# A change to a kernel

A Trainium2 kernel in Tile. Each change is traced through the code before it is run; then its result is given, and at the end why.

## The inputs

From the reference program:

~~~python
D_MODEL = 1024
BATCH = 1
SEQ = 512
DEPTH = 2
GRID_W = 64
CTX_LEN = 256
N_MIXERS = 2
N_MOD = 9
D_FF = 2816
GMLP_D_FF = 6 * D_MODEL
GMLP_HALF = GMLP_D_FF // 2
CHUNK = 128
GMLP_GROUPS = 8
HEAD_DIM = 128
N_HEADS = D_MODEL // HEAD_DIM
N_KV_HEADS = 2
Q_DIM = N_HEADS * HEAD_DIM
KV_DIM = N_KV_HEADS * HEAD_DIM
ROPE_THETA = 10000.0
Q_BLOCK = 128
LN_EPS = 1e-5
RMS_EPS = 1e-6
ALPHA = (2.0 * DEPTH) ** 0.25
BETA = (8.0 * DEPTH) ** -0.25
N_A = (DEPTH + 1) // 2
N_B = DEPTH // 2
kernel_name = "hybrid_gmlp_gqa_macaron_deepnorm_dit"
_drawn_inputs = setup_inputs
def setup_inputs(seed: int = 0) -> dict:
    key = jax.random.key(seed)
    ks = jax.random.split(key, 20)
    f32 = jnp.float32
    nrm = lambda k, shape, s: jax.random.normal(k, shape, f32) * s
    return {
        "x": nrm(ks[0], (BATCH, SEQ, D_MODEL), 1.0),
        "c": nrm(ks[1], (BATCH, D_MODEL), 1.0),
        "ctx": nrm(ks[2], (BATCH, CTX_LEN, D_MODEL), 1.0),
        "c_ctx": nrm(ks[3], (D_MODEL,), 1.0),
        "w_mod": nrm(ks[4], (DEPTH, D_MODEL, N_MOD * D_MODEL), D_MODEL ** -0.5),
        "b_mod": nrm(ks[5], (DEPTH, N_MOD * D_MODEL), 0.02),
        "ln_g": 1.0 + nrm(ks[6], (DEPTH, 3, D_MODEL), 0.02),
        "ln_b": nrm(ks[7], (DEPTH, 3, D_MODEL), 0.02),
        "ffn_w_in": nrm(ks[8], (DEPTH, 2, D_MODEL, 2 * D_FF), D_MODEL ** -0.5),
        "ffn_w_out": nrm(ks[9], (DEPTH, 2, D_FF, D_MODEL), BETA * D_FF ** -0.5),
        "gmlp_w_in": nrm(ks[10], (N_A, D_MODEL, GMLP_D_FF), D_MODEL ** -0.5),
        "gmlp_ln_g": 1.0 + nrm(ks[11], (N_A, GMLP_HALF), 0.02),
        "gmlp_ln_b": nrm(ks[12], (N_A, GMLP_HALF), 0.02),
        "gmlp_w_s": nrm(ks[13], (N_A, GMLP_GROUPS, CHUNK, CHUNK), CHUNK ** -0.5),
        "gmlp_b_s": 1.0 + nrm(ks[14], (N_A, GMLP_GROUPS, CHUNK), 0.02),
        "gmlp_w_out": nrm(ks[15], (N_A, GMLP_HALF, D_MODEL), BETA * GMLP_HALF ** -0.5),
        "attn_w_qkv": nrm(ks[16], (N_B, D_MODEL, Q_DIM + 2 * KV_DIM), D_MODEL ** -0.5),
        "attn_q_norm": 1.0 + nrm(ks[17], (N_B, HEAD_DIM), 0.02),
        "attn_k_norm": 1.0 + nrm(ks[18], (N_B, HEAD_DIM), 0.02),
        "attn_w_o": nrm(ks[19], (N_B, Q_DIM, D_MODEL), BETA * Q_DIM ** -0.5),
    }
def setup_inputs(seed=0):
    import zlib
    import numpy as np
    out = dict(_drawn_inputs(seed))
    spreads = {}
    factors = {'ctx': 6.167,
     'b_mod': 3.42,
     'gmlp_ln_g': 8.0,
     'gmlp_ln_b': 8.0,
     'gmlp_b_s': 8.0,
     'attn_q_norm': 8.0,
     'attn_k_norm': 8.0}
    for name, (base, spread) in spreads.items():
        noise = np.random.default_rng([zlib.crc32(name.encode()), seed]).standard_normal(out[name].shape)
        drawn = base * np.exp(spread * noise) if base else spread * noise
        out[name] = __import__('jax').numpy.asarray(drawn.astype(out[name].dtype))
    for name, factor in factors.items():
        out[name] = (out[name] * factor).astype(out[name].dtype)
    return out
~~~

## The kernel

This version passes the check below. Parts that the changes do not touch are left out, as marked.

~~~python
# ... lines 1 to 7 stand in the diff
AF = mybir.ActivationFunctionType
ALU = mybir.AluOpType
AX = mybir.AxisListType
P = 128
D = 1024
KD = D // P
LAT = 512
CTX = 256
NB_LAT = LAT // P
NB_CTX = CTX // P
NB = NB_LAT + NB_CTX
TOK = LAT + CTX
DEPTH = 2
N_MOD = 9
D_FF = 2816
GMLP_HALF = 3072
GMLP_CH = GMLP_HALF // P
GMLP_GROUPS = 8
HEAD_DIM = 128
N_HEADS = 8
N_KV = 2
GRID_W = 64
ALPHA = (2.0 * DEPTH) ** 0.25
LN_EPS = 1e-5
Z_EPS = LN_EPS / ALPHA**2
RMS_EPS = 1e-6
FF = D_FF // P
W_BUFS = 8
RAW_BUFS = 6
# ... lines 37 to 42 stand in the diff
OPENED = 6
KEPT, READ_BACK = 4, 10
KEPT_LAT, READ_BACK_LAT = 12, 9
AHEAD = 3
CLOSE, CLOSE_LAT = 6, 8
HALF = 3
HT = HALF * P
MOD_PLAN = [
    [(0, 2), (0, 3), (0, 4)],
    [(0, 5), (0, 6), (0, 7), (0, 8), (1, 0), (1, 1)],
    [(1, 5), (1, 2), (1, 3)],
    [(1, 6), (1, 4), (1, 7)],
    [],
    [(1, 8)],
]
class Pinned:
    def __init__(self, tc, engine):
        self.tc, self.engine = tc, engine
    def __getattr__(self, name):
        f = getattr(self.engine, name)
        def call(*args, **kwargs):
            return self.tc.keep_in_program_order(f(*args, **kwargs))
        return call
class Backbone:
    def __init__(self, tc, io):
        self.tc, self.nc, self.io = tc, tc.nc, io
        nc = tc.nc
        self.pe, self.dve, self.act = Pinned(tc, nc.tensor), nc.vector, nc.scalar
        self.sp, self.pool = Pinned(tc, nc.sync), Pinned(tc, nc.gpsimd)
    def run(self):
        tc = self.tc
        with (
            tc.tile_pool(name="const", bufs=1) as self.const,
            tc.tile_pool(name="main", bufs=1) as self.main,
            tc.tile_pool(name="small", bufs=2) as self.small,
            tc.tile_pool(name="dram", bufs=1, space=bass.MemoryType.DRAM) as self.dram,
        ):
            with ExitStack() as self.psum_stack:
                self.psum_layout(0)
                self.body()
    def psum_layout(self, pairs):
        self.psum_stack.close()
        pool = self.tc.tile_pool(name=f"psum{pairs}", bufs=8 - 2 * pairs, space=bass.MemoryType.PSUM)
        self.psum, self.pairs = self.psum_stack.enter_context(pool), pairs
    def bank(self):
        return self.psum.tile([P, 512], F32, tag="ps", name="ps")
    def pair(self):
        return self.psum.tile([P, 1024], F32, tag="pp", bufs=self.pairs, name="pp")
    def box(self, name, dt=F32R):
        return self.main.tile([P, 3072], dt, tag="box", bufs=9, name=name)
    def q(self, *shape):
        return self.main.tile([P, *shape], F32, tag="q", bufs=6, name="q")
    def sm(self, shape, name, bufs=4, dt=F32):
        if shape == [P]:
            name, bufs = "s512", 3
        return self.small.tile([P, *shape], dt, tag=name, name=name, bufs=bufs)
    def mm(self, out, lhsT, rhs, start, stop, **kw):
        self.pe.matmul(out, lhsT, rhs, start=start, stop=stop, **kw)
    def tp(self, out, in_):
        n = in_.shape[0]
        self.pe.transpose(out, in_, self.ident[0:n, 0:n])
    def split(self, hi, lo, src):
        i = self.act.copy(hi, src)
        self.dve.tensor_tensor(lo, src, hi.bitcast(F32), ALU.subtract)
        return i.ins
    def split_later(self, hi, lo, src, key=None):
        self.act.copy(hi, src)
        self.lows.append((key, lambda: self.dve.tensor_tensor(lo, src, hi.bitcast(F32), ALU.subtract)))
# ... lines 111 to 114 left out
    def slot(self, post, n=1, fills=0):
# ... lines 116 to 124 left out
    def rstd(self, var, n, mul=None, eps=LN_EPS):
        ve = self.sm([n], f"ve{n}")
        rs = self.sm([n], f"rs{n}", 8 if n == 4 else 4)
        if mul is None:
            self.dve.tensor_scalar(ve, var, eps, None, ALU.add)
        else:
            self.dve.tensor_scalar(ve, var, mul, eps, ALU.mult, ALU.add)
        self.last_rstd = self.nc.gpsimd.tensor_tensor(rs, ve, self.mhalf[:, 0:1].to_broadcast([P, n]), ALU.pow).ins
        return rs
    def weight_order(self):
        io = self.io
        jobs = []
        def ffn(l, s, strassen=True, kernel_start=False):
# ... lines 138 to 142 left out
            if strassen:
                jobs.append(("u", [cut(0, f, half) for f, half in start]))
            for f in range(FF):
                if strassen:
                    srcs = [cut(0, f, 0), cut(D_FF, f, 0), cut(D_FF, f, 1), cut(0, f, 1)]
                    jobs.append(("r" if f < OPENED else "s", srcs))
                else:
                    jobs.append(("u", [cut(o, f, half) for o in (0, D_FF) for half in range(2)]))
# ... lines 151 to 158 left out
        def out(wo, order, n):
            for x in range(0, len(order), n):
                jobs.append(("u", [piece(wo, f, half) for half in range(2) for f in order[x : x + n]]))
        def through(wo, n):
            for half, order in enumerate(Acts.orders(n, KEPT, READ_BACK)):
                jobs.append(("u", [piece(wo, f, half) for f in order]))
        wm = io["w_mod"][0].rearrange("(k p) f -> p k f", p=P)
        quarter = lambda q: [
            wm[:, 2 * j : 2 * j + 2, i * D + q * 256 : i * D + q * 256 + 256] for i in (1, 0) for j in range(4)
# ... lines 168 to 173 left out
        for cc in range(GMLP_HALF // 512):
            o = GMLP_HALF + cc * 512
            jobs.append(("u", [wi[k * P : k * P + P, o : o + 512] for k in range(KD)]))
        wi = wi.rearrange("(k p) f -> p k f", p=P)
        us = lambda j: [wi[:, 4 * half : 4 * half + 4, j * P : j * P + P] for half in range(2)]
        for j in range(GMLP_CH):
            jobs.append(("u", us(j)))
# ... lines 181 to 184 left out
        for o in (1024, 0, 512):
            jobs.append(("u", [wq[k * P : k * P + P, o : o + 512] for k in range(KD)]))
# ... lines 187 to 189 left out
        self.wsrc = [s for _, srcs in jobs for s in srcs]
        self.wraw, self.wready, self.wlive, self.raw_live, self.reserve = [], [], 0, 0, 0
        self.unit = self.units(jobs)
    def load_raw(self):
        while self.raw_live < RAW_BUFS and self.wsrc:
            src = self.wsrc.pop(0)
            raw = self.main.tile([P, 512], F32, tag="raw", bufs=RAW_BUFS, name="raw")
            dst = raw if len(src.shape) == 2 else raw[:, :].rearrange("p (a b) -> p a b", b=src.shape[2])
            self.sp.dma_start(dst, src)
            self.wraw.append(raw)
# ... lines 200 to 208 left out
    def unit_of(self, src):
        w = self.main.tile([P, 2, 512], F32R, tag="w", bufs=W_BUFS, name="w")
        self.split_later(w[:, 0], w[:, 1], src, w)
# ... lines 212 to 214 left out
    def units(self, jobs):
        dve = self.dve
        for kind, srcs in jobs:
            if kind == "u":
                for _ in srcs:
# ... lines 220 to 222 left out
                continue
            g1 = self.take()
            if kind == "s":
                yield self.unit_of(g1)
            u1, u2 = self.take(), self.take()
            s1, s2 = self.sums(), self.sums()
            dve.tensor_tensor(s1, u1, u2, ALU.add)
            dve.tensor_tensor(s2, s1, g1, ALU.subtract)
            yield self.unit_of(s2)
            dve.tensor_tensor(u1, g1, u1, ALU.subtract)
            w = self.unit_of(u1)
            self.drop(2)
            yield w
            yield self.unit_of(s1)
            g2 = self.take()
            if kind == "s":
                yield self.unit_of(g2)
            w = self.unit_of(u2)
            self.drop(1)
            yield w
            dve.tensor_tensor(s2, g2, s2, ALU.subtract)
            w = self.unit_of(s2)
            self.drop(1)
            yield w
    def pump(self, most=9):
        while self.wlive + self.reserve < W_BUFS and most:
            w = next(self.unit, None)
            if w is None:
                return
            self.wready.append(w)
            self.wlive += 1
            most -= 1
    def weights(self, n):
        while len(self.wready) < n:
            assert self.wlive + self.reserve < W_BUFS
            self.pump(1)
        out, self.wready = self.wready[:n], self.wready[n:]
        if any(key is w for key, _ in self.lows for w in out):
            self.flush()
        return out
    def release(self, n):
        self.wlive -= n
    def filler_raw(self):
        while len(self.mraw) < MRAW_BUFS and self.mseq:
            raw = self.main.tile([P, 512], F32, tag="mraw", bufs=MRAW_BUFS, name="mraw")
            self.sp.dma_start(raw, self.mseq.pop(0))
            self.mraw.append(raw)
    def next_raw(self):
        self.filler_raw()
        return self.mraw.pop(0)
    def zplace(self):
        return self.main.tile([P, 512], F32, tag="zraw", bufs=ZRAW_BUFS, name="zraw")
# ... lines 275 to 285 stand in the diff
                raw, dve = self.next_raw(), self.dve
                for c in range(nconds):
                    cs = self.cs[:, c * KD + k : c * KD + k + 1]
                    if k:
                        dve.scalar_tensor_tensor(accs[c], raw, cs, accs[c], ALU.mult, ALU.add)
                    else:
                        dve.tensor_scalar(accs[c], raw, cs, None, ALU.mult)
# ... lines 293 to 318 stand in the diff
        self.pending.append([n, f])
    def residual(self, prev, nblocks):
        for b in range(nblocks):
            self.sp.dma_start(self.z[b], self.zsrc[b])
        if prev is None:
            return
        for half in range(2):
            s = slice(half * 512, half * 512 + 512)
            rows = []
            for name in ("ln_g", "ln_b"):
                row = self.zplace()
                src = self.io[name][prev[0], prev[1], s].unsqueeze(0)
                self.sp.dma_start(row, src.to_broadcast([P, 512]))
                rows.append(row)
            for _ in range(1 if half else 3):
                yield
            for b in range(nblocks):
                z = self.z[b][:, s]
                self.dve.tensor_tensor(z, z, rows[0], ALU.mult)
                self.dve.tensor_tensor(z, z, rows[1], ALU.add)
                yield
    def residual_begin(self, prev, nblocks):
        self.zsum = [self.dram.tile([P, D], F32, name=f"zsum{b}") for b in range(nblocks)]
        self.z_begun = {(b, half) for b in range(nblocks) for half in range(2)}
        bias = self.io["ln_b"][prev[0], prev[1]].unsqueeze(0).to_broadcast([P, D])
        for b in range(nblocks):
            self.pool.dma_start(self.zsum[b], bias)
        self.zgain = [self.acc(), self.acc()]
        for half, gain in enumerate(self.zgain):
            src = self.io["ln_g"][prev[0], prev[1], half * 512 : half * 512 + 512]
            self.sp.dma_start(gain, src.unsqueeze(0).to_broadcast([P, 512]))
        self.zseq = [(b, half) for half in range(2) for b in range(nblocks)]
        self.zraw = []
        self.z_raw()
    def z_raw(self):
        while len(self.zraw) < ZRAW_BUFS - 1 and self.zseq:
            b, half = self.zseq.pop(0)
            raw = self.zplace()
            self.sp.dma_start(raw, self.zsrc[b][:, half * 512 : half * 512 + 512])
            self.zraw.append((b, half, raw))
    def residual_step(self):
        if self.zraw:
            b, half, raw = self.zraw.pop(0)
            self.z_raw()
            self.dve.tensor_tensor(raw, raw, self.zgain[half], ALU.mult)
            self.add_to_z(b, half, raw)
    def add_to_z(self, b, half, src):
        s = slice(half * 512, half * 512 + 512)
        op = ALU.add if (b, half) in self.z_begun else ALU.bypass
        self.z_begun.add((b, half))
        self.nc.gpsimd.dma_start(self.zsum[b][:, s], src, accum_op=op)
    def begin_sublayer(self, n):
        mods = [self.mod_unit(*m) for m in MOD_PLAN[n]]
        self.mseq += [
            self.io["w_mod"][l, k * P : k * P + P, i * D + half * 512 : i * D + half * 512 + 512]
            for l, i in MOD_PLAN[n]
            for half in range(2)
            for k in range(KD)
        ]
        if n == 0:
            mods.insert(0, self.vectors_rest())
        self.filler = (s for u in mods for s in u)
    def fill(self, n=1):
        for _ in range(n):
            with self.behind():
                for x in self.pending:
                    x[0] -= 1
                due = [x for x in self.pending if x[0] < 0]
                self.pending = [x for x in self.pending if x[0] >= 0]
                for _, f in due:
                    f()
                next(self.filler, None)
    @contextmanager
    def behind(self):
        with ExitStack() as stack:
            for i in (self.last_rstd, self.last_low):
                if i is not None:
                    stack.enter_context(self.tc.issue_after(i))
            yield
    def need(self, *units):
        for u in units:
            while u not in self.mod_done:
                self.fill()
    def load_gate(self, l, i, nblocks):
# ... lines 403 to 409 stand in the diff
        A = self.sm([2, KD], "modA", 2)
        B = self.sm([2, KD], "modB", 2)
        shift = self.modT[l][:, 0:nconds, i * KD : (i + 1) * KD]
        scale = self.modT[l][:, 0:nconds, (i + 1) * KD : (i + 2) * KD]
        a, b = A[:, 0:nconds], B[:, 0:nconds]
        dve.tensor_scalar(a, scale, 1.0, None, ALU.add)
        r = prev * KD
        bT = self.lnT[:, 1, r : r + KD].unsqueeze(1).to_broadcast([P, nconds, KD])
        gT = self.lnT[:, 0, r : r + KD].unsqueeze(1).to_broadcast([P, nconds, KD])
        dve.tensor_tensor(b, a, bT, ALU.mult)
        dve.tensor_tensor(b, b, shift, ALU.add)
        dve.tensor_tensor(a, a, gT, ALU.mult)
        self.A, self.B = A, B
    def new_h(self, kind, ntok=TOK):
        self.kind = kind
        if kind == "s":
            self.comb, self.made = {}, {"B11", "B21"}
            for name in ("B11", "B21"):
                self.new_comb(name)
            self.h32 = self.box("h32", F32)[:, :].rearrange("p (x k t) -> p x k t", x=2, k=4)
        else:
            self.h = [
                [self.box("h")[:, 0 : 4 * ntok].rearrange("p (k t) -> p k t", k=4) for _ in range(2)]
                for _ in range(2)
            ]
    def new_comb(self, name):
        self.comb[name] = self.box("comb")[:, :].rearrange("p (x k t) -> p x k t", x=2, k=4)
    def h_part(self, b, half):
        s = slice(b * P, b * P + P)
        if self.kind == "s":
            c = self.comb["B21" if half else "B11"]
            return c[:, 0, :, s], c[:, 1, :, s]
        return self.h[0][half][:, :, s], self.h[1][half][:, :, s]
    def hk(self, x, k):
        return self.h[x][k // 4][:, k % 4]
    def h_transposes(self, b, half):
        ps = self.bank()
        for kk in range(4):
            k = half * 4 + kk
            self.tp(ps[:, kk * P : kk * P + P], self.z[b][:, k * P : k * P + P])
        return ps
    def h_affine(self, b, half, ps, on_dve, h32):
        c = 0 if b < NB_LAT else 1
        for kk in range(4):
            k = half * 4 + kk
            s = slice(kk * P, kk * P + P)
            sc, bi = self.A[:, c, k : k + 1], self.B[:, c, k : k + 1]
            if on_dve:
                self.dve.tensor_scalar(h32[:, kk], ps[:, s], sc, bi, ALU.mult, ALU.add)
            else:
                self.act.activation(h32[:, kk], ps[:, s], AF.Identity, bias=bi, scale=sc)
    def h_modulate(self, *parts):
        out = []
        for b, half, ps, on_dve in parts:
# ... lines 464 to 468 left out
            out.append((*self.h_part(b, half), h32))
        lows = []
        for hi, lo, src in out:
            self.act.copy(hi, src)
            lows.append(
                lambda hi=hi, lo=lo, src=src: self.dve.tensor_tensor(lo, src, hi.bitcast(F32), ALU.subtract)
# ... lines 475 to 480 left out
    def combine(self):
        sub = lambda out, a, b: self.dve.tensor_tensor(out, a, b, ALU.subtract)
        cut = lambda t: t[:, :].rearrange("p (k t) -> p k t", t=P)
        at = lambda n: slice(n * P, n * P + P)
        part = lambda name, x, n: self.comb[name][:, x, :, at(n)]
        high = lambda name, n, src: self.act.copy(part(name, 0, n), src)
        def low(name, n, src):
            sub(part(name, 1, n), src, part(name, 0, n).bitcast(F32))
            if n == HALF - 1:
                self.made.add(name)
        h1, h2, t1, t4 = [], [], [], []
        for n in range(HALF):
            b = HALF + n
            banks = [self.h_transposes(b, half) for half in range(2)]
            h1.append(cut(self.z[b][:, 0:512]))
            h2.append(cut(self.z[b][:, 512:1024]))
# ... lines 497 to 501 left out
            t1.append(cut(self.zplace()))
# ... lines 503 to 507 left out
            t4.append(cut(self.main.tile([P, 512], F32, tag="mraw", bufs=MRAW_BUFS, name="t4")))
# ... lines 509 to 547 left out
    def norm_stats(self, st):
        mv = self.sm([2], "mv")
        self.dve.bn_aggr(mv, st)
        return mv, self.rstd(mv[:, 1:2], 1, eps=Z_EPS)
    def norm_bias(self, mv, rs):
        nb = self.sm([1], "nb")
        self.dve.scalar_tensor_tensor(nb, mv[:, 0:1], -1.0, rs, ALU.mult, ALU.mult)
        return nb
    def products(self, ps, b, acts, ws, first=True, last=True):
# ... lines 557 to 563 left out
    def gated(self, b, half, ps, factor, tmp=None):
        s = slice(half * 512, half * 512 + 512)
# ... lines 566 to 568 left out
        self.dve.scalar_tensor_tensor(tmp, ps, factor / ALPHA, self.gate[:, c, s], ALU.mult, ALU.mult)
        return tmp
    def accumulate(self, b, half, acts, ws, factor):
        ps = self.bank()
        self.products(ps, b, acts, ws)
        self.add_to_z(b, half, self.gated(b, half, ps, factor))
    def add_gated(self, b, half, ps, factor, st):
        z = self.z[b][:, half * 512 : half * 512 + 512]
        self.dve.tensor_tensor(z, z, self.gated(b, half, ps, factor), ALU.add)
# ... lines 578 to 580 left out
        for half in range(2):
            self.products(banks[half], b, acts, ws[half * n : half * n + n], first)
        return [lambda half=half: self.add_gated(b, half, banks[half], factor, st) for half in range(2)]
    def stats(self, nblocks):
        st = self.sm([NB, 2, 6], "st", 1)
        return [st[:, b] for b in range(nblocks)]
    def out_proj(self, acts, l, i, factor, end, prev, gate_at=2):
# ... lines 588 to 595 left out
        for half, order in enumerate(orders):
            body = n - CLOSE * half
            for x in range(body):
                f = order[x]
                (w,) = self.weights(1)
                for b in range(NB):
                    if not x:
                        if half:
                            z = self.z[b][:, 0:512]
                            adds.append((b, z, self.gated(b, 0, banks[b], factor)))
                        banks[b] = self.bank()
# ... lines 607 to 618 left out
                if adds and x:
                    b, z, tmp = adds.pop(0)
                    self.dve.tensor_tensor(z, z, tmp, ALU.add)
# ... lines 622 to 642 left out
    def out_proj_latent(self, acts, l, i, factor, end, prev):
# ... lines 644 to 649 left out
        for x in range(n - CLOSE_LAT):
            ws = self.weights(2)
            for b in range(NB_LAT):
                for half in range(2):
                    if not x:
                        banks[b, half] = self.bank()
# ... lines 656 to 700 left out
    def product(self, ps, name, go_on=False):
# ... lines 702 to 705 left out
        for k in range(4):
            s = slice(k * P, k * P + P)
# ... lines 708 to 712 left out
    def part_bank(self):
        return self.bank()[:, 0:HT]
# ... lines 715 to 726 left out
    def new_pieces(self, f):
        if f in (0, 2):
            if f == 2:
                t = self.main.tile([P, 4, HT], F32, tag="gate", bufs=1, name="pieces")
# ... lines 731 to 733 left out
        elif f == 4:
            self.pieces += [self.q(512)[:, 0:HT] for _ in range(2)]
        elif f == 5:
# ... lines 737 to 740 left out
        for f, half in seq:
            self.slot(self.open_half(f, half), 1)
            self.release(1)
    def tile_strassen(self, place, opened, fills):
        act, dve = self.act, self.dve
        T1, T2 = slice(0, HT), slice(HT, TOK)
        temp = lambda: self.q(512)[:, 0:HT]
        def step(ps, name, post, go_on=False, fills=0):
# ... lines 749 to 751 left out
        add = lambda out, a, b: dve.tensor_tensor(out, a, b, ALU.add)
# ... lines 753 to 758 left out
        step(b2, "T2", lambda: add(v, v, b2))
        w = temp()
        step(b4, "T3", lambda: add(w, v, b4), fills=fills)
        step(b3, "T1", lambda: add(w, w, b3))
# ... lines 763 to 770 left out
        def first():
            add(c, v, b4)
# ... lines 773 to 776 left out
        def second():
            add(v, v, b3)
# ... lines 779 to 796 left out
        self.slots = on
        self.dve = Pinned(self.tc, self.nc.vector) if on else self.nc.vector
        self.act = Pinned(self.tc, self.nc.scalar) if on else self.nc.scalar
    def in_proj(self, out, ws, cols, first=True, last=True):
        for x, w in enumerate(ws):
            for kk in range(4):
                k = 4 * x + kk
                s = slice(kk * P, kk * P + P)
                self.mm(out, w[:, 0, s], self.hk(0, k)[:, cols], k == 0, False)
                self.mm(out, w[:, 0, s], self.hk(1, k)[:, cols], False, False)
                self.mm(out, w[:, 1, s], self.hk(0, k)[:, cols], False, k == KD - 1)
    def opening_latent(self):
        ws = [self.weights(4) for _ in range(2)]
        banks = [[self.bank(), self.bank()] for _ in range(2)]
        early, late = slice(0, 2 * P), slice(2 * P, LAT)
# ... lines 812 to 825 left out
    def ffn_latent(self, l, i, nblocks, end, prev):
        acts = Acts(self, FF, LAT, KEPT_LAT, READ_BACK_LAT, f"act{l}{i}_")
        cols = slice(0, LAT)
# ... lines 829 to 844 left out
        for f in range(f, FF):
            pg, pu = self.bank(), self.bank()
# ... lines 847 to 858 left out
    def token_proj(self, blocks, evacuate, fills=1, between=None):
        banks = {}
        def part(w, k, b):
            s = slice(b * P, b * P + P)
# ... lines 863 to 865 left out
            self.mm(banks[b], hl, w[:, 0], False, k == KD - 1)
        if self.hooks:
            groups = [blocks[:2], blocks[2:4], blocks[4:]]
        elif between is not None:
# ... lines 870 to 873 left out
        if len(groups) > 1:
            ws = self.weights(KD)
        for group in groups:
            for b in group:
                banks[b] = self.bank()
            for k in range(KD):
                w = ws[k] if len(groups) > 1 else self.weights(1)[0]
                for b in group:
                    part(w, k, b)
                    if k == KD - 1:
# ... lines 884 to 887 left out
                if group is groups[-1]:
                    self.release(1)
                    if k < KD - 1:
# ... lines 891 to 894 left out
    def gmlp(self, l, i, nblocks, end, prev):
        nc, io, dve, act = self.nc, self.io, self.dve, self.act
        CC = GMLP_HALF // 512
        spill = [self.dram.tile([TOK, 512], F32, name=f"v_spill{cc}") for cc in range(CC)]
        vst = [self.const.tile([P, CC, 6], F32, name=f"vst{b}") for b in range(NB)]
        vbox = self.box("v", F32)
        bias = vbox[:, 3 * TOK : 3 * TOK + 4 * P].rearrange("p (n t) -> p n t", n=4)
        vbox = vbox[:, 0 : 3 * TOK].rearrange("p (n b t) -> p n b t", n=3, b=NB)
        ws_raw = {}
        def load_ws(g):
            if g < GMLP_GROUPS:
                wg = ws_raw[g] = self.sm([P], "w_s")
                self.sp.dma_start(wg, io["gmlp_w_s"][0, g])
        def group(g):
            bs, r = bias[:, g % 2], bias[:, 2 + g % 2]
            self.sp.dma_start(bs, io["gmlp_b_s"][0, g].unsqueeze(0).to_broadcast([P, P]))
            yield
            ps = self.bank()
            self.tp(ps[:, 0:P], ws_raw.pop(g))
# ... lines 914 to 916 left out
            ps = self.bank()
            self.mm(ps[:, 0 : 2 * P], self.ones, wT, True, True)
            dve.tensor_copy(r, ps[:, 0:P])
            dve.tensor_tensor(r, r, ps[:, P : 2 * P], ALU.add)
            yield wT, r, bs
        for cc in range(CC):
# ... lines 923 to 929 left out
            if cc == CC - 1:
# ... lines 931 to 933 left out
                self.later(4, lambda: next(following))
# ... lines 935 to 943 left out
        def fetch(j):
            if j < GMLP_CH:
                vr = vbox[:, j % 3]
                src = spill[j // 4][:, (j % 4) * P : (j % 4) * P + P].rearrange("(b p) c -> p b c", p=P)
                self.sp.dma_start(vr, src)
                vraw.append((j, vr))
        def normed(on_act=NB):
            j, vr = vraw.pop(0)
            for b in range(NB):
                n, r = nb[:, b : b + 1], rs[:, b : b + 1]
                if b < on_act:
                    act.activation(vr[:, b], vr[:, b], AF.Identity, bias=n, scale=r)
                else:
                    dve.tensor_scalar(vr[:, b], vr[:, b], r, n, ALU.mult, ALU.add)
# ... lines 958 to 964 left out
        for b in range(NB):
            mv = self.sm([2], "mv")
# ... lines 967 to 972 left out
        def spatial(vn, wT):
            mix = []
            for bb in range(NB // 2):
                ps = self.bank()
# ... lines 977 to 981 left out
                mix.append(ps)
            return mix
        def project():
            ws = self.weights(2)
            banks = [self.part_bank(), self.part_bank()]
            for x, ps in enumerate(banks):
                self.in_proj(ps, ws, slice(x * HT, x * HT + HT))
# ... lines 989 to 991 left out
        for j in range(GMLP_CH):
# ... lines 993 to 1005 left out
            if j and j + 1 < GMLP_CH:
                us.append(project())
# ... lines 1008 to 1010 left out
            base = self.sm([P], "base", 2)
            dve.scalar_tensor_tensor(base, r, self.sguT[:, GMLP_CH + j : GMLP_CH + j + 1], bs, ALU.mult, ALU.add)
# ... lines 1013 to 1015 left out
            base3 = base[:, :].unsqueeze(1).to_broadcast([P, 2, P])
            for step in range(2):
                for bb in range(NB // 2):
                    ph = mix[bb][:, :].rearrange("p (b s t) -> p b s t", s=2, t=P)
                    so = S3[:, 2 * bb : 2 * bb + 2]
                    dve.scalar_tensor_tensor(
                        so, ph[:, :, step], gain, so if step else base3, ALU.mult, ALU.add
                    )
            if j + 1 < GMLP_CH:
                vns.append(normed(NB if j else 3))
            for x, ps in enumerate(banks):
                cols = slice(x * HT, x * HT + HT)
# ... lines 1028 to 1036 left out
    def rms(self, x, nh):
        sq = self.q(512)[:, 0 : nh * P]
        self.act.activation(sq, x, AF.Square)
        ss = self.sm([nh], f"ss{nh}")
        self.dve.tensor_reduce(ss, sq.rearrange("p (h d) -> p h d", d=P), AX.X, ALU.add)
        return self.rstd(ss, nh, mul=1.0 / HEAD_DIM, eps=RMS_EPS)
    def rope(self, x, b):
        dve = self.dve
        t = self.rope_t[:, b].unsqueeze(1).to_broadcast([P, N_KV, 2, 64])
        w = self.q(2, N_KV, 2, 64)
        x1, x2 = x[:, :, 0:64], x[:, :, 64:128]
        for n, y in enumerate((x1, x2)):
            dve.tensor_tensor(w[:, n], y.unsqueeze(2).to_broadcast([P, N_KV, 2, 64]), t, ALU.mult)
        dve.tensor_tensor(x1, w[:, 0, :, 0], w[:, 1, :, 1], ALU.subtract)
        dve.tensor_tensor(x2, w[:, 0, :, 1], w[:, 1, :, 0], ALU.add)
    def rope_tables(self):
        self.rope_q = []
        for n in range(2):
            t = self.main.tile([P, NB_LAT, 2, 64], F32, tag="sums", bufs=2, name="rope_q")
            g = self.qk_gain[:, 0, n * 64 : n * 64 + 64].unsqueeze(1).to_broadcast([P, NB_LAT, 64])
            for x in range(2):
                self.dve.tensor_tensor(t[:, :, x], self.rope_t[:, :, x], g, ALU.mult)
            self.rope_q.append(t)
    def rope_gain(self, x, b):
# ... lines 1061 to 1063 left out
        for n, y in enumerate((x1, x2)):
            t = self.rope_q[n][:, b].unsqueeze(1).to_broadcast([P, 4, 2, 64])
            dve.tensor_tensor(w[n], y.unsqueeze(2).to_broadcast([P, 4, 2, 64]), t, ALU.mult)
        dve.tensor_tensor(x1, w[0][:, :, 0], w[1][:, :, 1], ALU.subtract)
        dve.tensor_tensor(x2, w[0][:, :, 1], w[1][:, :, 0], ALU.add)
    def transposed(self, src, dst):
        n = len(src)
        ps = self.bank()
        for x in range(n):
            self.tp(ps[:, x * P : x * P + P], src[x])
        view = ps[:, 0 : n * P].rearrange("p (n t) -> p n t", t=P)
        return lambda: self.split(dst[0], dst[1], view)
    def attention(self, l, i, nblocks, end, prev):
        nc, io, dve, act = self.nc, self.io, self.dve, self.act
# ... lines 1078 to 1088 left out
        self.sp.dma_start(self.rope_t, io["rope"].rearrange("(b p) s f -> p b s f", p=P))
# ... lines 1090 to 1111 left out
        def new_qT(half, p):
            box = self.box("qT")
            qT[half, p] = box[:, 0:2048].rearrange("p (x h t) -> p x h t", x=2, h=4)
            boxes.append(box)
            o_t[len(boxes) - 1] = box[:, 2048:3072].rearrange("p (x t) -> p x t", x=2)
        def q_transposed(half, b):
            o = slice((b % 2) * P, (b % 2) * P + P)
            dst = [qT[half, b // 2][:, x, :, o] for x in range(2)]
            for h in range(4):
                qT_of[4 * half + h, b] = [d[:, h] for d in dst]
            self.transposed([q_tok[half][b][:, h] for h in range(4)], dst)()
# ... lines 1123 to 1138 left out
        def scores(n):
# ... lines 1140 to 1143 left out
            for c in (slice(0, 512), slice(512, TOK)):
# ... lines 1145 to 1147 left out
            nm = self.sm([1], "nm")
            dve.tensor_reduce(nm, sc[:, 0:TOK], AX.X, ALU.max, negate=True)
# ... lines 1150 to 1152 left out
        def softmax(n, sc, nm, rs):
            p = pring[:, (n + 2) % 4]
            su = self.sm([1], "su")
            act.activation(p, sc[:, 0:TOK], AF.Exp, bias=nm, scale=rs, accum_out=su)
# ... lines 1157 to 1163 left out
        def probs(n, p):
            o = slice((n % 2) * P, (n % 2) * P + P)
# ... lines 1166 to 1172 left out
        def values(pr):
            h, b = units[2 * pr]
            v = vv[:, h // 4]
            po = self.bank()[:, 0 : 2 * P]
# ... lines 1177 to 1187 left out
            c = slice(b * P, b * P + 2 * P)
# ... lines 1189 to 1205 left out
        q1 = self.main.tile([P, NB_LAT, 4, P], F32, tag="gate", bufs=1, name="q_tok")
        q_tok.append([q1[:, b] for b in range(NB_LAT)])
# ... lines 1208 to 1226 left out
        for n in range(len(units)):
# ... lines 1228 to 1239 left out
            if n % 2:
                queue.append(values(n // 2))
            if n < 14 and n >= 4 and n % 3 == 1:
                q_transposed(1, n // 3 - 1)
                if n == 13:
                    self.load_gate(l, i + 2, NB_LAT)
            for b in out_at.get(n, ()):
                if b == 0:
                    wo = self.weights(8)
                    acts = outputs(0)
                for half in range(2):
                    self.accumulate(b, half, acts, wo[4 * half : 4 * half + 4], 1.0)
                if b == NB_LAT - 1:
                    self.release(8)
            if n % 2:
                self.pump(2)
            if n >= 2 and n % 3 == 2:
                self.residual_step()
        wo = self.weights(8)
        self.psum_layout(0)
        self.new_z(nblocks)
        for b in range(nblocks):
            self.sp.dma_start(self.z[b], self.zsum[b])
        st = self.stats(nblocks)
        def closing(b):
            if b == 1:
                while queue:
                    step()
            banks = [self.bank(), self.bank()]
            return self.close(b, banks, outputs(1), wo, 1.0, st[b]), st[b]
        end.run(NB_LAT, closing)
        self.release(8)
    def setup(self):
        nc, io, const = self.nc, self.io, self.const
        self.ident = const.tile([P, P], F32, name="ident")
        make_identity(nc, self.ident)
        one = const.tile([P, 1], F32, name="one")
        nc.gpsimd.memset(one, 1.0)
        self.mhalf = const.tile([P, 1], F32, name="mhalf")
        nc.gpsimd.memset(self.mhalf, -0.5)
        self.cs = const.tile([P, 2 * KD], F32, name="cs")
        self.modT = [const.tile([P, 2, N_MOD * KD], F32, name=f"modT{l}") for l in range(DEPTH)]
        self.lnT = const.tile([P, 2, DEPTH * 3 * KD], F32, name="lnT")
        self.sguT = const.tile([P, 2 * GMLP_CH], F32, name="sguT")
        self.qk_gain = const.tile([P, 2, P], F32, name="qk_gain")
        self.ones = const.tile([P, P], F32R, name="ones")
        self.bT = const.tile([P, 2 * KD], F32, name="bT")
        steps = [
            self.columns(self.cs, [io["c"][0], io["c_ctx"]], AF.Silu),
            self.columns(self.bT, [io["b_mod"][0, 0 : 2 * D]]),
        ]
        self.dve.tensor_copy(self.ones, one[:, :].to_broadcast([P, P]))
        for f in steps:
            f()
        self.csr = const.tile([P, KD, 4], F32R, name="csr")
# ... lines 1295 to 1301 stand in the diff
            self.sp.dma_start(rows[n : n + s.shape[0], :], s)
            n += s.shape[0]
        def finish():
            ps = self.bank()
            self.tp(ps[:, 0:n], rows[0:n, :])
            if func is None:
                src = ps[:, 0:n]
                if len(dst.shape) == 3:
                    src = src.rearrange("p (a b) -> p a b", a=dst.shape[1])
                self.dve.tensor_copy(dst, src)
            else:
                self.act.activation(dst, ps[:, 0:n], func)
        return finish
    def vectors_rest(self):
        io = self.io
        def read(*args):
            self.later(READ_LATER, self.columns(*args))
        for t, name in enumerate(("ln_g", "ln_b")):
            read(self.lnT[:, t], [io[name].rearrange("l j d -> (l j d)")])
        for t, name in enumerate(("attn_q_norm", "attn_k_norm")):
            self.sp.dma_start(self.qk_gain[:, t], io[name].to_broadcast([P, P]))
        def rest():
            read(self.sguT, [io["gmlp_ln_g"][0], io["gmlp_ln_b"][0]])
            self.dve.tensor_scalar(self.qk_gain[:, 0], self.qk_gain[:, 0], HEAD_DIM ** -0.5, None, ALU.mult)
        self.later(READ_LATER + 1, rest)
        yield
    def start(self):
        io, act, dve = self.io, self.act, self.dve
        Q = D // 4
        self.new_h("s")
        A = self.A = self.sm([2, KD], "modA", 2)
        B = self.B = self.modT[0][:, :, 0:KD]
        self.new_z(NB)
        for q in range(4):
            for b in range(HALF):
                c = slice(q * Q, q * Q + Q)
                self.nc.gpsimd.dma_start(self.z[b][:, c], io["x"][0, b * P : b * P + P, c])
        def gemv(q):
            row = self.bank()
            for n in range(2):
                for j in range(4):
                    (w,) = self.weights(1)
                    w = w[:, :, :].rearrange("p x (a b) -> p x a b", b=Q)
                    for a in range(2):
                        k = 2 * j + a
                        o = row[0:4, n * Q : n * Q + Q]
                        self.mm(o, self.csr[:, k], w[:, 0, a], k == 0, False)
                        self.mm(o, self.csr[:, k], w[:, 1, a], False, k == KD - 1)
                    self.release(1)
                    self.pump(2)
            rs = self.q(512)
            act.copy(rs[0:4, :], row[0:4, :])
            return rs
        def vectors(q, rs):
            ps = self.bank()
            for x in range(4):
                self.tp(ps[:, 4 * x : 4 * x + 4], rs[0:4, x * P : x * P + P])
            ks = slice(2 * q, 2 * q + 2)
            for n, i in enumerate((1, 0)):
                js = slice(i * KD + 2 * q, i * KD + 2 * q + 2)
                m = self.modT[0][:, :, js]
                view = ps[:, 8 * n : 8 * n + 8].rearrange("p (k s c) -> p s c k", s=2, c=2)
                dve.tensor_tensor(m, view[:, 0], self.bT[:, js].unsqueeze(1).to_broadcast([P, 2, 2]), ALU.add)
                dve.tensor_tensor(m, view[:, 1], m, ALU.add)
                if i:
                    dve.tensor_scalar(A[:, :, ks], m, 1.0, None, ALU.add)
        def latent(q):
            banks = [self.bank(), self.bank()]
            for x, ps in enumerate(banks):
                for b in range(HALF):
                    k = 2 * q + x
                    self.tp(ps[:, b * P : b * P + P], self.z[b][:, k * P : k * P + P])
            def finish():
                for x, ps in enumerate(banks):
# ... lines 1376 to 1378 left out
                    if x == 0:
                        act.activation(h32, ps[:, 0:HT], AF.Identity, bias=bi, scale=sc)
                    else:
                        dve.tensor_scalar(h32, ps[:, 0:HT], sc, bi, ALU.mult, ALU.add)
# ... lines 1383 to 1388 left out
        for q in range(4):
# ... lines 1390 to 1393 left out
            if q == 2:
                for b in range(HALF, NB):
                    src = io["x"][0, b * P : b * P + P] if b < NB_LAT else io["ctx"][0, (b - NB_LAT) * P : (b - NB_LAT) * P + P]
                    self.sp.dma_start(self.z[b], src)
# ... lines 1398 to 1403 left out
    def new_z(self, nblocks):
        self.z = []
        for b in range(nblocks):
            if b % HALF == 0:
                box = self.box("z", F32)
            self.z.append(box[:, (b % HALF) * D : (b % HALF) * D + D])
    def body(self):
# ... lines 1411 to 1413 left out
        self.mod_done, self.mod_sent, self.mods, self.zhat = set(), set(), {}, None
        self.last_rstd = self.last_low = None
        self.lows, self.slots, self.filler = [], False, iter(())
# ... lines 1417 to 1429 left out
        for n, (f, l, i, nblocks, _) in enumerate(plan):
# ... lines 1431 to 1434 left out
class Acts:
    def __init__(self, k, n, ntok, keep, back, name):
        self.k, self.n, self.ntok, self.back = k, n, ntok, back
        self.per, self.keep, self.free = 3072 // (2 * ntok), keep, n - keep
        self.dram = [k.dram.tile([P, ntok], F32, name=f"{name}{f}") for f in range(self.free)]
        self.at, self.raw, self.order, self.fresh = {}, {}, Acts.orders(n, keep, back), 0
# ... lines 1441 to 1449 left out
    def place(self, f):
        k = self.k
        if f < self.free:
# ... lines 1453 to 1456 left out
            def done(cols, src):
                if cols.stop == self.ntok:
                    k.pool.dma_start(self.dram[f], to)
# ... lines 1460 to 1464 left out
        return None, lambda cols, src: k.split_later(m[:, 0, cols], m[:, 1, cols], src)
    def feed(self, half, most):
        wanted = self.wanted[half]
        while len(self.raw) < most and wanted:
            f = wanted.pop(0)
            parts = []
            for o in range(0, self.ntok, self.width):
                raw = self.k.q(512)[:, 0 : self.width]
                cols = slice(o, o + self.width)
                self.k.sp.dma_start(raw, self.dram[f][:, cols])
                parts.append((cols, raw))
# ... lines 1476 to 1490 left out
class End:
    def __init__(self, k, n, l, j, nxt):
        self.k, self.n, self.l, self.j, self.nxt = k, n, l, j, nxt
    def begin(self, nblocks):
# ... lines 1495 to 1497 left out
        if self.nxt is None:
            rows = k.box("rows", F32)
            self.g, self.b = rows[:, 0:D], rows[:, D : 2 * D]
            for t, name in ((self.g, "ln_g"), (self.b, "ln_b")):
                k.sp.dma_start(t, k.io[name][self.l, self.j].unsqueeze(0).to_broadcast([P, D]))
# ... lines 1503 to 1507 left out
        k.zhat = [k.dram.tile([P, D], F32, name=f"zhat{self.n}_{b}") for b in range(blocks)]
# ... lines 1509 to 1513 left out
    def inner(self, nblocks, close):
        k = self.k
        lows = []
        for b in range(nblocks):
# ... lines 1518 to 1521 left out
            for add in adds[1:]:
                add()
            mv, rs = k.norm_stats(st)
            final = b == nblocks - 1 and nblocks == NB_LAT
            if 0 < b <= self.early:
                banks = [k.h_transposes(b - 1, half) for half in range(2)]
                if final:
                    parts = [(b - 1, 0, banks[0], False), (b - 1, 1, banks[1], True)]
                    nb = k.norm_bias(mv, rs)
                    k.act.activation(k.z[b], k.z[b], AF.Identity, bias=nb, scale=rs)
# ... lines 1532 to 1539 left out
            if not final:
                k.act.activation(k.z[b], k.z[b], AF.Identity, bias=nb, scale=rs)
# ... lines 1542 to 1548 left out
    def last(self, nblocks, close):
# ... lines 1550 to 1552 left out
        for b in range(nblocks):
            adds, st = close(b)
            for add in adds:
                add()
            mv = k.sm([2], "mv")
# ... lines 1558 to 1561 left out
            if b == nblocks - 1:
                z, mu = k.z[b], mv[:, 0:1]
                for s in (slice(0, 512), slice(512, D)):
                    k.dve.scalar_tensor_tensor(z[:, s], z[:, s], mu, self.g[:, s], ALU.subtract, ALU.mult)
                for s in (slice(0, 512), slice(512, D)):
                    k.dve.scalar_tensor_tensor(z[:, s], z[:, s], rs, self.b[:, s], ALU.mult, ALU.add)
                    k.sp.dma_start(k.io["out"][0, b * P : b * P + P, s], z[:, s])
                break
            nb = k.norm_bias(mv, rs)
            def late(b=b, rs=rs, nb=nb):
                for eng, s in ((k.dve, slice(0, 512)), (k.nc.gpsimd, slice(512, D))):
                    z = k.z[b][:, s]
                    k.act.activation(z, z, AF.Identity, bias=nb, scale=rs)
                    eng.tensor_tensor(z, z, self.g[:, s], ALU.mult)
                    eng.tensor_tensor(z, z, self.b[:, s], ALU.add)
                    k.sp.dma_start(k.io["out"][0, b * P : b * P + P, s], z)
def backbone(tc, io):
    Backbone(tc, io).run()
_INS = [
    "x", "c", "ctx", "c_ctx", "w_mod", "b_mod", "ln_g", "ln_b", "ffn_w_in", "ffn_w_out",
# ... lines 1582 to 1584 left out
def rope_table():
    import numpy as np
# ... lines 1587 to 1589 left out
    rows, cols = (t // GRID_W).astype(np.float32), (t % GRID_W).astype(np.float32)
    ang = np.concatenate([rows[:, None] * freqs, cols[:, None] * freqs], axis=1)
    return np.ascontiguousarray(np.stack([np.cos(ang), np.sin(ang)], axis=1).astype(np.float32))
def kernel(**inputs):
    import numpy as np
    import concourse.bacc as bacc
    from concourse.bass_utils import run_bass_kernel_spmd
    nc = bacc.Bacc("TRN2", target_bir_lowering=False, num_devices=1)
    arrays, io = {}, {}
    for name in _INS + ["rope"]:
        a = rope_table() if name == "rope" else np.ascontiguousarray(inputs[name])
        arrays[f"in_{name}_dram"] = a
        io[name] = nc.dram_tensor(
            f"in_{name}_dram", a.shape, mybir.dt.from_np(a.dtype), kind="ExternalInput"
        ).ap()
    io["out"] = nc.dram_tensor("out_0_dram", (1, LAT, D), F32, kind="ExternalOutput").ap()
# ... lines 1606 to 1609 left out
~~~

## The check

Each version is built for the chip and then run in the instruction-level simulator with its race detector on. The run must end, and the outputs must be finite and agree with the reference within bounds. A version can fail by a data race, a semaphore race, a deadlock, NaN or inf, wrong values, a read of memory that it has not written, or a refusal by the build. The simulator fills memory that was never written with NaN and refuses most reads of bytes that still belong to an earlier tile. Tile gives a tile its slot at its first write; tiles of one tag take their slots in the order in which the code first writes them, while other ready work may be reordered; a deadlock over slots is found when the kernel is built.

## Change 1, to the kernel above

~~~diff
--- before.py
+++ after.py
@@ -1,7 +1,7 @@
 from contextlib import ExitStack, contextmanager, nullcontext
 import concourse.bass as bass
 import concourse.tile as tile
-from concourse import bass_isa, mybir
+from concourse import mybir
 from concourse.masks import make_identity
 F32 = mybir.dt.float32
 F32R = mybir.dt.float32r
@@ -37,6 +37,7 @@
 MRAW_BUFS = 3
 ZRAW_BUFS = 3
 READ_LATER, TURN_LATER = 4, 7
+PARTIAL = 16
 FIRST_OPEN = [(2, 0), (3, 0), (4, 0)]
 SECOND_OPEN = [(2, 1), (0, 0), (3, 1), (1, 0), (4, 1), (0, 1), (5, 0), (1, 1), (5, 1)]
 OPEN = [(0, 0), (1, 0), (0, 1), (2, 0), (1, 1), (3, 0), (2, 1), (4, 0), (3, 1), (5, 0), (4, 1), (5, 1)]
@@ -275,11 +276,8 @@
     def acc(self):
         return self.main.tile([P, 512], F32, tag="acc", bufs=4, name="acc")
     def mod_unit(self, l, i):
-        nc, io = self.nc, self.io
         nconds = self.nconds(l, i)
-        m = self.mods[l, i] = self.dram.tile([2, D], F32, name=f"mod{l}{i}")
-        for c in range(nconds):
-            self.pool.dma_start(m[c : c + 1, :], io["b_mod"][l, i * D : i * D + D].unsqueeze(0))
+        m = self.mods[l, i] = self.dram.tile([nconds, P, D], F32, name=f"mod{l}{i}")
         for half in range(2):
             accs = [self.acc() for _ in range(nconds)]
             for k in range(KD):
@@ -293,26 +291,43 @@
                 self.filler_raw()
                 if k < KD - 1:
                     yield
-            s = slice(half * 512, half * 512 + 512)
             for c in range(nconds):
-                nc.gpsimd.partition_all_reduce(accs[c], accs[c], P, bass_isa.ReduceOp.add)
-                nc.gpsimd.dma_start(m[c : c + 1, s], accs[c][0:1, :], accum_op=ALU.add)
+                self.pool.dma_start(m[c, :, half * 512 : half * 512 + 512], accs[c])
             yield
-        self.mod_sent.add((l, i))
-        if i % 3 == 2:
-            self.mod_done.add((l, i))
-        elif {(l, i - i % 3), (l, i - i % 3 + 1)} <= self.mod_sent:
-            self.later(READ_LATER, lambda: self.mod_columns(l, i - i % 3))
+        bias = self.io["b_mod"][l, i * D : i * D + D].unsqueeze(0).unsqueeze(0)
+        def fold(n):
+            if n == P:
+                self.pool.dma_start(m[:, 0:1], bias.to_broadcast([nconds, 1, D]), accum_op=ALU.add, max_dma_last_dim=4096)
+            else:
+                self.pool.dma_start(m[:, 0:n], m[:, n : 2 * n], accum_op=ALU.add, max_dma_last_dim=4096)
+            if n > (1 if i % 3 == 2 else PARTIAL):
+                self.later(0, lambda: fold(n // 2))
+                return
+            self.mod_sent.add((l, i))
+            if i % 3 == 2:
+                self.mod_done.add((l, i))
+            elif {(l, i - i % 3), (l, i - i % 3 + 1)} <= self.mod_sent:
+                self.later(0, lambda: self.mod_columns(l, i - i % 3))
+        self.later(0, lambda: fold(P))
     def nconds(self, l, i):
         return 2 if (l, i) < (1, 5) else 1
     def mod_columns(self, l, i):
         n = self.nconds(l, i)
-        srcs = [self.mods[l, x][c : c + 1, :] for c in range(n) for x in (i, i + 1)]
-        view = self.modT[l][:, 0:n, i * KD : (i + 2) * KD]
-        f = self.columns(view, [s.rearrange("o d -> (o d)") for s in srcs])
-        assert TURN_LATER > READ_LATER
+        rows = []
+        for c in range(n):
+            for x in (i, i + 1):
+                row = self.sm([P], "rows", 4)
+                src = self.mods[l, x][c, 0:PARTIAL].rearrange("r (k p) -> (r k) p", p=P)
+                self.sp.dma_start(row, src)
+                rows.append(row)
         def finish():
-            f()
+            ps = self.bank()
+            for x, row in enumerate(rows):
+                self.tp(ps[:, x * P : x * P + P], row)
+            for c in range(n):
+                src = ps[:, 2 * c * P : 2 * (c + 1) * P].rearrange("p (x r k) -> p x k r", x=2, r=PARTIAL)
+                dst = self.modT[l][:, c, i * KD : (i + 2) * KD].rearrange("p (x k) -> p x k", x=2)
+                self.dve.tensor_reduce(dst, src, AX.X, ALU.add)
             self.mod_done.update({(l, i), (l, i + 1)})
         self.later(TURN_LATER - READ_LATER, finish)
     def later(self, n, f):
@@ -403,7 +418,7 @@
         self.need((l, i))
         gate = self.main.tile([P, 2, D], F32, tag="gate", bufs=1, name="gate")
         for c in range(2 if nblocks > NB_LAT else 1):
-            self.sp.dma_start(gate[:, c], self.mods[l, i][c : c + 1, :].to_broadcast([P, D]))
+            self.sp.dma_start(gate[:, c], self.mods[l, i][c, 0:1].to_broadcast([P, D]))
         self.gate = gate
     def mod_vectors(self, l, i, nconds, prev):
         dve = self.dve
@@ -1295,7 +1310,7 @@
         cs = self.cs[:, :].rearrange("p (c k) -> p k c", k=KD)
         self.last_split = self.split(self.csr[:, :, 0:2], self.csr[:, :, 2:4], cs)
     def columns(self, dst, srcs, func=None):
-        rows = self.sm([P], "rows", 2)
+        rows = self.sm([P], "rows", 4)
         n = 0
         for s in srcs:
             s = s.rearrange("(k p) -> k p", p=P)
~~~

### Trace

1. Hunks in order.
 - Imports: `bass_isa` goes.
 - Constants: `PARTIAL = 16`.
 - `mod_unit`: the DRAM tile becomes `[nconds, P, D]`. The two memory-preset DMAs and `partition_all_reduce` go. All 128 partial rows are stored, and `fold` sums them in DRAM by accumulating DMAs chained through `later(0, ...)`.
 - `mod_columns`: one `[P]` small tile per (condition, vector), up to four; transposes fill up to 512 columns of one bank, then `tensor_reduce` runs over 16 rows.
 - `load_gate`: reads `m[c, 0:1]`.
 - `columns`: asks for `"rows", 4` in place of 2.

2. Import. The only printed use of `bass_isa` was the removed all-reduce. Other lines are left out, so nothing is concluded from them.

3. Stores. Per half, `self.pool.dma_start(m[c, :, half * 512 : half * 512 + 512], accs[c])` moves a [128,512] tile into a [128,512] slice. Two halves cover all 1024 columns of all 128 rows for each c, and `fold(P)` is queued only after both. Is any row read unwritten? No: every row of `m` has its store before the first fold. The DMA does not cast, both sides are F32 and it is issued from gpsimd; "DMA: Bandwidth & Descriptors" in the Trainium skill ties accumulate to SWDGE, which this is.

4. Fold arithmetic. n=128: bias into row 0, shape [nconds,1,1024] on both sides. n=64: rows 0..63 += 64..127. n=32: 0..31 += 32..63. n=16: 0..15 += 16..31. For shift and scale `16 > 16` is false, so 16 rows remain. Gates go on with 8, 4, 2, 1; at n=1 row 0 += row 1, then `1 > 1` ends it. The bias enters once, since row 0 is always kept. Source and destination rows are disjoint in each DMA and no destination is named twice.

5. Order of the folds. The same DMA page warns that an accumulate beside another access of the same bytes loses writes unless the earlier semaphore is waited for. Each fold reads and writes regions of the DRAM tile `m`, and Tile records read and write dependencies on pool tiles and makes the waits. `mod_done` is set when instructions are traced, and the later reads of `m` carry the data dependency. The legality of `max_dma_last_dim=4096` for this instruction is not decided by any printed line.

6. Column layout. `m[c, 0:16].rearrange("r (k p) -> (r k) p")` gives 128 rows of 128, partition r*8+k. The transpose puts vector x of condition c at column (2c+x)*128 + r*8 + k. The view `"p (x r k) -> p x k r"` with r=16 gives k=8, matches [P,2,8] in `dst`, and reduces over r. Four transposes use 512 fp32 columns, exactly one bank. One PSUM input on VectorE is legal. Values are right.

7. Gate. `m[c, 0:1]` is [1,1024], broadcast to [P, D] after `need` has run the chain to n=1. `need` keeps calling `fill()`, which runs `pending` even with the filler exhausted. This closes.

8. Small tiles. `row = self.sm([P], "rows", 4)` calls `sm` with shape `[P]`. There, `if shape == [P]: name, bufs = "s512", 3` overwrites both arguments. The tag `s512` therefore has three slots, not four, shared with `"w_s"` and `"base"`. The 4 in both changed lines has no effect.

9. Can four rows live at once? For n=2, `mod_columns` issues four `self.sp.dma_start(row, src)` in a row, and the transposes that free the rows are in `finish`, queued with `later(TURN_LATER - READ_LATER, finish)`, that is `later(3, ...)`. Counts after appending: 3, then 2, 1, 0, -1; `finish` runs in the fourth following fill. With all three slots free, rows 0 to 2 take them and row 3 waits for `tp(row0)`. SP is `Pinned`, so every SP DMA issued in those four fills stands behind row 3. Formerly `columns` took a single tile holding up to 32 rows.

10. Does the wait resolve by itself? `tp(row0)` needs only row 0 and a bank, so four transposes in sequence would drain. But PE is pinned too: everything PE was given in the four fills must finish first. The question is whether any of it needs something behind row 3.

11. First call, sublayer 0: (0,3) and (0,4). (0,4) is the last unit of `MOD_PLAN[0]`, so the filler is out of `mraw` loads by then. Weights have up to 8 ready units and 6 raw tiles ahead of PE. This call may get through; the lines fixing how many products lie between fills are left out.

12. Sublayer 1, the gMLP: after (0,7), three units of 16 steps are done, 48 fills from six units. `fold` takes four fills, then `mod_columns(0, 6)` runs, with `nconds(0, 6)` = 2: four rows. The filler is then inside (0,8), consuming one `mraw` tile per fill with three ahead. The first fill pops a loaded one, the second and third also; the fourth consumer, before `finish`, needs a load issued after row 3. Its DVE work is stuck until `tp(row0)`.

13. In the gMLP other users of the tag stand in the way. `load_ws` writes `wg = ... self.sm([P], "w_s")` on SP ahead of its transpose, so a `w_s` tile can hold one slot, leaving two for four rows; SP then stops at row 2 already. `base = self.sm([P], "base", 2)` is written for each j. Tiles of one tag are first written in code order, so a `base` after row 3 waits for row 3, hence for `tp(row0)`.

14. Follow that `base`. It feeds `scalar_tensor_tensor(so, ph[:, :, step], gain, so if step else base3, ...)`, which reads the three `mix` banks. Each j takes three `mix` banks and two `part_bank` banks, five of eight. If the next j's PE work is placed before `finish`, it wants banks that `base` keeps held, and PE is pinned, so `tp(row0)` is never reached. The cycle: row 3 → slot of row 0 → `tp(row0)` → earlier matmuls → banks → `base` → row 3. `fetch(j)` on SP stands behind it as well, and later `spatial` needs its `vr`.

15. Is a j inside the window? The fill counts per cc and per j are left out. The six units make 96 steps and there are 6 cc passes with roughly 8 steps each, so about half are left for the 24 j passes and `out_proj`, at most near two per j. Four fills then span about two j or more. The call at about fill 53 falls near the start of that loop. The second call, (1,0) with (1,1), comes after step 96 plus the folds, near the end of the loop or after it, again with four rows.

16. Later: (1,3)/(1,4) in sublayer 3 also has four rows with (1,7) running. (1,6)/(1,7) has `nconds` 1, two rows, which fit.

17. Weighing. The arithmetic, coverage of `m`, layout and DRAM order close. The outstanding fault is the four simultaneously live rows in a three-slot tag, with the freeing transposes placed four fills later behind pinned PE work that depends on pinned SP loads and on `base` of the same tag. The forecast is a slot deadlock, found at build; the reservation is the unprinted placement of fills.

Verdict before the run: it deadlocks (chance of passing: 22 in 100).

### Result

The version deadlocked.

~~~text
DeadlockException: Deadlock detected!
Tile s512_7135 (needed by I-7136, InstDMACopy from kernel.py::65) is waiting for a slot of tag 's512' (without tag= or offset=, a tile's tag is its name) of pool 'small' (bufs=3); all of that tag's slots are held by s512_7129, s512_7131, s512_7133.
If the tiles on a line above must be live at the same time, raise bufs= for their tag or give some of them another tag.
  line 1621, in kernel: with tile.TileContext(nc) as tc:
~~~

## Trying a fix

Step 9 found it: `s512_7135`, needed by I-7136, is likely row 3, and holders 7129, 7131 and 7133 rows 0 to 2 of one `mod_columns` call. The repair must need fewer live tiles; four partial rows per vector fit one tile, without raising `bufs=3`.

~~~diff
--- before.py
+++ after.py
@@ -38,5 +38,5 @@
 ZRAW_BUFS = 3
 READ_LATER, TURN_LATER = 4, 7
-PARTIAL = 16
+PARTIAL = 4
 FIRST_OPEN = [(2, 0), (3, 0), (4, 0)]
 SECOND_OPEN = [(2, 1), (0, 0), (3, 1), (1, 0), (4, 1), (0, 1), (5, 0), (1, 1), (5, 1)]
@@ -314,21 +314,20 @@
     def mod_columns(self, l, i):
         n = self.nconds(l, i)
-        rows = []
+        row = self.sm([P], "rows", 4)
+        w = PARTIAL * KD
         for c in range(n):
-            for x in (i, i + 1):
-                row = self.sm([P], "rows", 4)
-                src = self.mods[l, x][c, 0:PARTIAL].rearrange("r (k p) -> (r k) p", p=P)
-                self.sp.dma_start(row, src)
-                rows.append(row)
+            for x in range(2):
+                o = (2 * c + x) * w
+                src = self.mods[l, i + x][c, 0:PARTIAL].rearrange("r (k p) -> (r k) p", p=P)
+                self.sp.dma_start(row[o : o + w, :], src)
         def finish():
             ps = self.bank()
-            for x, row in enumerate(rows):
-                self.tp(ps[:, x * P : x * P + P], row)
+            self.tp(ps[:, 0 : 2 * n * w], row[0 : 2 * n * w, :])
             for c in range(n):
-                src = ps[:, 2 * c * P : 2 * (c + 1) * P].rearrange("p (x r k) -> p x k r", x=2, r=PARTIAL)
+                src = ps[:, 2 * c * w : 2 * (c + 1) * w].rearrange("p (x r k) -> p x k r", x=2, r=PARTIAL)
                 dst = self.modT[l][:, c, i * KD : (i + 2) * KD].rearrange("p (x k) -> p x k", x=2)
                 self.dve.tensor_reduce(dst, src, AX.X, ALU.add)
             self.mod_done.update({(l, i), (l, i + 1)})
-        self.later(TURN_LATER - READ_LATER, finish)
+        self.later(1, finish)
     def later(self, n, f):
         self.pending.append([n, f])
~~~

Four vectors of 4 × 8 rows fill 128 partitions of one tile, so a call takes one slot, as before the change, and no space is added. Folds 8 and 4 delay the reads by two fills; `later(1, finish)` keeps `finish` in the ninth fill. With one condition only 64 partitions are transposed, all written. The remaining risk is a fault in the accumulating DRAM DMAs or another pinned-queue cycle that the deadlock hid. Chance of passing: 77 in 100.

The patched version passed the check.

The run confirms that one tile per call, with `finish` two fills after its loads, ends the deadlock; the patched version was not run on a chip. The patch cures the fault. It gives up partial rows (16 to 4) and two fills of delay before `finish`; `later(1, finish)` was not tested alone. "must need fewer live tiles" is too strong: the message also offers a larger `bufs=` or another tag. `columns` still asks for `"rows", 4`, which has no effect.

## Why change 1 failed

Tiles that are all loaded before the first of their readers need a slot each at the same time, unless that first reader can run before the last load, which it can only where nothing queued ahead of it depends on that load. The slot count is the one the helper `sm` finally passes, and `Pinned` fixes the queue order. Before the change, `mod_columns` went through `columns`, which put all its source rows into one tile, so a call held one slot until `finish`.

On a chip. The build stops while the instructions are being ordered, so no program exists and nothing reaches a chip.

The trace in hindsight. Steps 8 and 9 decided it, and both hold: the overridden arguments leave three slots for four rows.

The results do not settle which call stopped, nor the `base` and bank ring of steps 13 and 14; the evenly spaced ids give no support to a `w_s` holder.

Steps 11 and 15 rested on left-out fill placement and guesses.

The patched version passed with the folds in DRAM kept, so the accumulating DMAs of steps 3 to 5, and the `max_dma_last_dim=4096` that step 5 left open, stand in the check.

To carry over. When a change makes several tiles through a helper and delays their readers, read the helper for arguments it overrides, then count the tiles live at once against the real tag's slots, above all where the loading and reading queues are pinned in program order.
